# A change to a kernel

A Trainium2 kernel in raw Bass. Each change is traced through the code before it is run; then its result is given, and at the end why.

## The inputs

From the reference program:

~~~python
D_MODEL = 1024
BATCH = 1
SEQ = 512
DEPTH = 2
GRID_W = 64
CTX_LEN = 256
HEAD_DIM = 64
N_GROUPS = 4
MIX_WIDTH = D_MODEL
GROUP_WIDTH = MIX_WIDTH // N_GROUPS
GROUP_HEADS = GROUP_WIDTH // HEAD_DIM
Q_BLOCK = 128
ROPE_THETA = 10000.0
NORM_EPS = 1e-6
NEG_INF = -1e30
GQA_KV_HEADS = 2
MLA_Q_RANK = D_MODEL // 4
MLA_KV_RANK = D_MODEL // 8
MLA_NOPE_DIM = 64
MLA_ROPE_DIM = 32
MLA_V_DIM = GROUP_WIDTH // GROUP_HEADS
RWKV_DECAY_LORA = 64
RWKV_ICLR_LORA = 64
RWKV_GATE_LORA = 160
RWKV_GN_EPS = 64e-5
SWA_KV_HEADS = 2
WINDOW = 128
D_FF = 4 * D_MODEL
A_COLS = GROUP_WIDTH + 2 * GQA_KV_HEADS * HEAD_DIM
B_COLS = MLA_Q_RANK + MLA_KV_RANK + MLA_ROPE_DIM
C_COLS = 3 * GROUP_WIDTH + RWKV_DECAY_LORA + RWKV_ICLR_LORA + RWKV_GATE_LORA
D_COLS = GROUP_WIDTH + 2 * SWA_KV_HEADS * HEAD_DIM
IN_COLS = A_COLS + B_COLS + C_COLS + D_COLS
IN_CUTS = (A_COLS, A_COLS + B_COLS, A_COLS + B_COLS + C_COLS)
kernel_name = 'hybrid_parallel_group_flow_block'
~~~

The reference program's inputs, by name, type and shape:

~~~text
x: float32 [1, 512, 1024]
c: float32 [1, 1024]
ctx: float32 [1, 256, 1024]
c_ctx: float32 [1024]
w_mod: float32 [2, 1024, 6144]
b_mod: float32 [2, 6144]
g_pre_mix: float32 [2, 1024]
g_post_mix: float32 [2, 1024]
g_pre_mlp: float32 [2, 1024]
g_post_mlp: float32 [2, 1024]
w_in: float32 [2, 1024, 2496]
gqa_q_norm: float32 [2, 64]
gqa_k_norm: float32 [2, 64]
mla_q_norm: float32 [2, 256]
mla_kv_norm: float32 [2, 128]
mla_w_uq: float32 [2, 256, 384]
mla_w_ukv: float32 [2, 128, 512]
rwkv_mu: float32 [2, 1056]
rwkv_w0: float32 [2, 2, 256]
rwkv_w2: float32 [2, 2, 64, 256]
rwkv_a0: float32 [2, 2, 256]
rwkv_a2: float32 [2, 2, 64, 256]
rwkv_k_k: float32 [2, 2, 256]
rwkv_k_a: float32 [2, 2, 256]
rwkv_r_k: float32 [2, 4, 64]
rwkv_g2: float32 [2, 160, 256]
rwkv_ln_w: float32 [2, 256]
rwkv_ln_b: float32 [2, 256]
swa_sink: float32 [2, 4]
w_out: float32 [2, 1024, 1024]
w_mlp1: float32 [2, 1024, 4096]
w_mlp2: float32 [2, 4096, 1024]
~~~

## The kernel

This version passes the check below. Parts that the changes do not touch are left out, as marked.

~~~python
from contextlib import ExitStack
import concourse.bass as bass
from concourse import mybir
import numpy as np
ALU = mybir.AluOpType
ACT = mybir.ActivationFunctionType
AX = mybir.AxisListType
F32 = mybir.dt.float32
BF16 = mybir.dt.bfloat16
F32R = mybir.dt.float32r
ds = bass.ds
P = 128
DM = 1024
KT = DM // P
LAT = 512
# ... lines 16 to 18 left out
NB = NBL + NBC
# ... lines 20 to 23 left out
SLAB = 1024
# ... lines 25 to 41 left out
DECAY = 0.6065306597126334
CH = 64
LEVELS = (2, 4, 8, 16, 32)
NEG = -1e30
A_Q, A_K, A_V, D_Q, D_K, D_V, C_Q, C_KV = 0, 2, 3, 4, 6, 7, 8, 10
R_R, R_K, R_V, R_WA, R_GL, R_MISC = 11, 13, 15, 17, 18, 19
LAST = DEPTH - 1
OUT_ORDER = (0, 1, 2, 3, 6, 7, 4, 5)
# ... lines 50 to 60 left out
K_ID, K_ONES, K_BD, K_ROT64, K_ROT96 = range(5)
NKF = 5
M_AB, M_PAIR, M_STEP = 0, 256, 384
M_ID = M_STEP + 64 * len(LEVELS)
NKM = M_ID + 64
# ... lines 66 to 70 left out
W_SCAN, SCAN_HALF = 4608, 6400
ABR, AKR, AN, AV, TN, TT, ZZ, TOKS, XM = 0, 1024, 2048, 2560, 3072, 3584, 4096, 5120, 6144
RM, NS_ = TN, ABR
WORK = 18432
F_SLAB = NZ * TOK
F_WORK = F_SLAB + SLOTS * SLAB
FLAT = F_WORK + WORK
W_HI, W_LO, W_SPLIT = 0, KT * TOK, 14336
def backbone(nc, xT_d, cT_d, pcol_d, constf_d, constm_d, rope_d, wmask_d, wmod_d, win_d, wout_d, w1_d, w2_d,
             uq_d, ukv_d, w2a2_d, g2_d, ln_d, smask_d, out_d):
    with ExitStack() as ctx:
# ... lines 82 to 85 left out
        def sem(name):
            return ctx.enter_context(nc.semaphore(name))
# ... lines 88 to 90 left out
        zT, slab, work = flat[:, 0:F_SLAB], flat[:, F_SLAB:F_WORK], flat[:, F_WORK:FLAT]
        place["zT"], place["work"] = place["flat"], place["flat"] + 4 * F_WORK
        pcol = sb("pcol", DEPTH * NPC)
        kf = sb("kf", NKF * P)
        km = sb("km", NKM, BF16)
# ... lines 96 to 102 left out
        bon = sb("bon", NB * 4)
        dec = sb("dec", 8 * NB)
        eps = sb("eps", 1)
        ps = ctx.enter_context(nc.psum_tensor("ps", [P, 4096], F32))
# ... lines 107 to 120 left out
        next_row = zT[:, 2 * KT * TOK:2 * KT * TOK + 2048]
# ... lines 122 to 137 left out
        qa, qd = (zT[:, t * TOK:t * TOK + 2 * P].rearrange("p (r t) -> p r t", r=2) for t in (C_Q, C_Q + 1))
        over_sum = zT[:, C_Q * TOK + 2 * P:C_Q * TOK + 3 * P]
        vwin = zT[:, C_KV * TOK + 384:C_KV * TOK + 768]
        qb = wv(W_QT, 4, P)
        kwin = zT[:, C_KV * TOK:C_KV * TOK + 384]
# ... lines 143 to 151 left out
        part_hi, part_lo, part_h, part_mlp = (
            parts(name, over, at, KT * TOK)[:, :].rearrange("p (k t) -> p k t", k=KT)
            for name, over, at in (("part_hi", "work", W_HI), ("part_lo", "work", W_LO), ("part_h", "hT", 0),
                                   ("part_mlp", "zT", KT * TOK)))
        pre_hi, pre_lo = (part_hi, None, part_mlp), part_h
        o_hi, o_lo = part_hi, part_h
        h1_hi, h1_lo = part_hi, part_lo
        h1 = zv[:, 2 * KT:2 * KT + 2, :]
        yT = zv[:, 0:KT, :]
        sq = zv[:, KT:2 * KT, :]
        NS, RS, SUMS = 2048, 2560, 1024
# ... lines 163 to 169 stand in the diff
        vtok = zT[:, 8 * TOK:10 * TOK].rearrange("p (b f) -> p b f", b=NB)
        bonus_in = zv[:, R_K:R_K + 2, :]
        yrev = zT[:, R_K * TOK:(R_K + 2) * TOK].rearrange("p (b f) -> p b f", b=NB)
        w2a2, g2a, g2b = wv(W_W2A2, 1024), wv(W_G2A, 256), work[0:32, W_G2B:W_G2B + 256]
        smask = wv(W_SMASK, TOK)
        sg, aa, rn = wv(W_SG, 4, TOK), wv(W_A, 4, TOK), wv(W_RN, 4, TOK)
        def cells(half, off, *dims):
            return bass.AP(flat, 64 * max(half, 0) * FLAT + off, [[FLAT, P if half < 0 else 64], *dims])
        def bank(half, off, *dims):
            return bass.AP(ps, 64 * max(half, 0) * 4096 + off, [[4096, P if half < 0 else 64], *dims])
        C1 = [1, 64]
        RV, DI = F_SLAB, F_SLAB + 6 * 512
        CHD, RING = 15 * TOK, 15 * TOK + 2048
        HALF = [F_WORK + W_SCAN + x * SCAN_HALF for x in range(2)]
        ei = wv(W_RN, 4, TOK)
        FOUR = ((0, 0), (1, 1), (0, 1), (1, 0))
        FORWARD, BACKWARD = (4, 5, 0, 1, 2, 3), (5, 4, 3, 2, 1, 0)
        def blocks(s, x):
            return FORWARD[2 * s + x], BACKWARD[2 * s + x]
        def state(s, k):
            return RING + (4 * s + k) % 5 * 256
        def side(k, g):
# ... lines 192 to 198 stand in the diff
        s_tile = [sem(f"s_tile{q}") for q in range(SLOTS)]
        s_silu = sem("s_silu")
        s_modps = sem("s_modps")
        s_modrow = sem("s_modrow")
        s_modT = sem("s_modT")
# ... lines 204 to 214 left out
        s_h = sem("s_h")
        s_hlo = sem("s_hlo")
        s_xup = sem("s_xup")
        s_ev = sem("s_ev")
        s_ev2 = sem("s_ev2")
# ... lines 220 to 226 stand in the diff
        s_prec = sem("s_prec")
        s_psp = sem("s_psp")
        s_pn = sem("s_pn")
        s_pair = sem("s_pair")
        s_paire = sem("s_paire")
# ... lines 232 to 255 left out
        s_gate = sem("s_gate")
# ... lines 257 to 265 left out
        s_bonin = sem("s_bonin")
        s_bonps = sem("s_bonps")
        s_bon = sem("s_bon")
        def pair(name):
            return [sem(f"{name}{g}") for g in range(2)]
        s_aa = sem("s_aa")
        s_cs, s_ex, s_dec = sem("s_cs"), sem("s_ex"), sem("s_dec")
        s_D, s_DI, s_ake = pair("s_D"), pair("s_DI"), pair("s_ake")
        s_ab, s_abm, s_ak, s_akm = pair("s_ab"), pair("s_abm"), pair("s_ak"), pair("s_akm")
        s_tn, s_tt = pair("s_tn"), pair("s_tt")
# ... lines 276 to 288 stand in the diff
        s_ote = sem("s_ote")
        s_otl = sem("s_otl")
        s_out = sem("s_out")
        def scored(l, b0):
            return (NB * 12 + 4) * l + (12 * NBL + 2 if b0 else 0)
# ... lines 294 to 304 left out
        STEPS = 3
        B_CTX, B_IN, B_OUT = slice(4, 6), slice(1, 3), slice(0, 4, 3)
        ident2 = km[:, M_ID:M_ID + 64]
        def visit(l, s):
            return STEPS * l + s
# ... lines 310 to 340 left out
        def _(sp):
            sp.dma_start(cT[:, :], cT_d).then_inc(s_const, 16)
            sp.dma_start(pcol[:, :].rearrange("p (l n) -> p l n", l=DEPTH),
                         pcol_d.rearrange("l p n -> p l n")).then_inc(s_const, 16)
            sp.dma_start(kf[:, :], constf_d).then_inc(s_const, 16)
            used = [0]
            def stream(src, first, n):
                with sp.Fori(0, n // SLOTS) as i:
                    for q in range(SLOTS):
                        sp.wait_ge(s_used[q], 1 + used[0] + i)
                        sp.dma_start(slab[:, q * SLAB:(q + 1) * SLAB],
                                     src[ds(first + i * SLOTS + q, 1), :, :].rearrange("a p n -> (a p) n")
                                     ).then_inc(s_slab[q], 16)
                used[0] += n // SLOTS
            for l in range(DEPTH):
                if l == 0:
                    for k in range(KT):
# ... lines 358 to 367 stand in the diff
                    sp.wait_ge(s_R[x], 2 * visit(l, STEPS))
                for n in range(KT):
                    q = n % SLOTS
                    if n == 1:
                        sp.wait_ge(s_st, stepped(l, STEPS - 1) + 3)
                    sp.wait_ge(s_used[q], 1 + used[0] + n // SLOTS)
                    sp.dma_start(slab[:, q * SLAB:(q + 1) * SLAB], wout_d[l * KT + n, :, :]).then_inc(s_slab[q], 16)
                used[0] += KT // SLOTS
                stream(wmod_d, (MOD_FROM[l] + MOD_MIX) * SLOTS, MOD_TAIL * SLOTS)
                with sp.Fori(0, FFG) as i:
                    for half, src in ((0, w1_d), (1, w2_d)):
                        for k in range(KT):
                            q = k % SLOTS
                            sp.wait_ge(s_used[q], 1 + i * 4 + (used[0] + 2 * half + k // SLOTS))
                            sp.dma_start(slab[:, q * SLAB:(q + 1) * SLAB],
                                         src[ds(i * KT + (l * FFG * KT + k), 1), :, :].rearrange("a p n -> (a p) n")
                                         ).then_inc(s_slab[q], 16)
                used[0] += 4 * FFG
                if l < LAST:
                    sp.wait_ge(s_ev, 1 + 60 * (l + 1))
                    for k in range(2 * SLOTS):
                        sp.dma_start(early_next[k], wmod_d[(l + 1) * NMOD + k, :, :]).then_inc(s_mod[k // SLOTS], 16)
                    stream(wmod_d, (l + 1) * NMOD + 2 * SLOTS, 2 * SLOTS)
            for k in range(KT):
                sp.wait_ge(s_xup, DEPTH * 2 * KT - KT + k + 1)
                sp.dma_start(out_d[:, k, :], xv[:, k, 0:LAT]).then_inc(s_out, 16)
            sp.wait_ge(s_out, 16 * KT)
        @block.gpsimd
        def _(pool):
# ... lines 397 to 399 left out
            def split(q, fill, tile, hi_done=None):
                src = slab[:, q * SLAB:(q + 1) * SLAB]
                if hi_done is None:
# ... lines 403 to 405 left out
                    ch.link(pool.tensor_copy(whi[q % 2], src))
                else:
                    pool.wait_ge(s_whi, hi_done)
                pool.tensor_tensor(wlo[q % 2], src, whi[q % 2], ALU.subtract).then_inc(s_used[q], 1)
# ... lines 410 to 426 left out
            for l in range(DEPTH):
# ... lines 428 to 457 left out
                for i, (dst, src) in enumerate(((w2a2, w2a2_d[l]), (g2a, g2_d[l, :, 0:256]), (g2b, g2_d[l, 0:32, 256:512]),
                                                (smask, smask_d))):
                    pool.dma_start(dst, src).then_inc(s_rtab, 16)
# ... lines 461 to 492 left out
                for f in range(2):
                    pool.tensor_tensor(bonus_in[:, f, :], bonus_in[:, f, :], zv[:, R_R + f, :],
                                       ALU.mult).then_inc(s_bonin, 1)
# ... lines 496 to 504 left out
                for x in range(2):
                    pool.wait_ge(s_y[x], answered(l, STEPS))
# ... lines 507 to 510 left out
        def _(act):
            nc_ = nc.scalar
            def par(l, name, k=0):
                return pcol[:, l * NPC + PC[name] + k:l * NPC + PC[name] + k + 1]
# ... lines 515 to 517 left out
            def squares(l, which, src, first=0, last=KT):
                t = TOK if which == 0 or l < DEPTH - 1 else LAT
                for k in range(first, last):
# ... lines 521 to 528 left out
                    nc_.activation(sq[:, k, 0:t], src[:, k, 0:t], ACT.Square).then_inc(s_sq, 1)
            def root(n, nb):
                act.wait_ge(s_ssq, n + 1)
                nc_.activation(rcol[:, 0:nb], ps[:, NS:NS + nb] if narrow(n) else rcol[:, 0:nb], ACT.Sqrt,
                               scale=1.0 / DM,
# ... lines 534 to 541 left out
            for l in range(DEPTH):
                def mod_rows(done, n, bank_at, row, col):
                    act.wait_ge(done, n)
                    nc_.activation(row[:, col * 512:(col + 1) * 512], ps[:, bank_at * 512:(bank_at + 1) * 512],
                                   ACT.Copy).then_inc(s_modrow, 1)
# ... lines 547 to 565 left out
                for n, tile in enumerate(ORDER):
# ... lines 567 to 570 left out
                    nc_.activation(zv[:, tile, 0:t], ps[:, (q % 2) * 1024:(q % 2) * 1024 + t], ACT.Copy).then_inc(s_ev, 1)
# ... lines 572 to 579 left out
                for n in range(12):
                    if n == 2:
                        act.wait_ge(s_roped, 11 * l + 6)
                        nc_.activation(kB[64:96], zv[64:96, R_MISC, :].unsqueeze(1).to_broadcast([32, 4, TOK]),
                                       ACT.Copy).then_inc(s_krc, 1)
# ... lines 585 to 603 left out
                def queries(group, off):
                    if group == 1:
                        nc_.activation(qb[0:96], qB[0:96, :, ds(off, P)], ACT.Copy, scale=96.0 ** -0.5).then_inc(s_qb, 1)
                    else:
                        q, tile, done = ((qa, A_Q, s_qa), None, (qd, D_Q, s_qd))[group]
                        nc_.activation(q, zv[:, tile:tile + 2, ds(off, P)], ACT.Copy, scale=0.125).then_inc(done, 1)
                for group in range(3):
                    queries(group, 0)
                for n, b0 in streams(l):
# ... lines 613 to 625 left out
                    with act.Fori(0, n) as i:
                        at = i * 12 + heads0
                        done = i * 12 + turned0
                        def turned(h):
# ... lines 630 to 632 left out
                            nc_.activation(probT[:, h % 2, 0:w], ps[:, 2048:2048 + w], ACT.Copy).then_inc(s_pta, 1)
                        for p in range(6):
# ... lines 635 to 642 left out
                            nc_.activation(over_sum, ps[:, SPREAD_AT:SPREAD_AT + P], ACT.Copy).then_inc(s_spre, 1)
# ... lines 644 to 655 left out
                nc_.activation(zv[0:32, R_MISC, :], zv[0:32, R_MISC, :], ACT.Sigmoid).then_inc(s_gate, 1)
                for n in range(4):
                    nc_.activation(rn[:, n, :], zv[:, R_K + n % 2, :], ACT.Square, scale=par(l, "k_k", n)).then_inc(s_kkq, 1)
                mod_rows(s_used[SLOTS - 1], F_REST[l] + 4, 4, scan_rows, 0)
                for n in range(12):
                    if n == 7:
                        mod_rows(s_used[SLOTS - 1], F_REST[l] + 5, 4, scan_rows, 1)
                    if n == 2:
                        act.wait_ge(s_kks, l + 1)
                        nc_.activation(small[:, 0:48], ps[:, KS:KS + 48], ACT.Sqrt).then_inc(s_kkr, 1)
# ... lines 666 to 677 left out
                    elif n < 10:
                        ins = nc_.activation(sg[:, n - 6, :], ps[:, o:o + TOK], ACT.Sigmoid, bias=par(l, "w0", n - 6))
                    elif n == 10:
                        ins = nc_.activation(gtok[:, 0:4, :], ps[:, o:o + 1024].rearrange("p (b f) -> p b f", b=4), ACT.Copy)
                    else:
                        ins = nc_.activation(gtok[:, 4:6, :], ps[:, o:o + 512].rearrange("p (b f) -> p b f", b=2), ACT.Copy)
                    ins.then_inc(s_rpe, 1)
                mod_rows(s_used[SLOTS - 1], F_REST[l] + 6, 5, scan_rows, 2)
                for n in range(4):
                    act.wait_ge(s_cs, 4 * l + n + 1)
                    src = sg[:, n, :] if n >= 2 else cs[:, n, :]
                    end = CH - 1 if n < 2 else 0
                    nc_.activation(dec[:, 2 * NB * n:2 * NB * (n + 1)], src[:, end:TOK:CH], ACT.Exp,
                                   scale=-DECAY).then_inc(s_dec, 1)
                    nc_.activation(ei[:, n, :], src, ACT.Exp, scale=DECAY).then_inc(s_ex, 1)
                    act.wait_ge(s_dec, 4 * l + n + 1)
                    nc_.activation(cs[:, n, :], src, ACT.Exp, scale=-DECAY).then_inc(s_ex, 1)
                mod_rows(s_used[SLOTS - 1], F_REST[l] + 7, 4, scan_rows, 0)
                def masked_keys(s, x):
                    act.wait_ge(s_ak[x], visit(l, s) + 1)
                    nc_.activation(cells(-1, HALF[x] + AKR, [1, 1024]), ps[:, 2048 * x + 1024:2048 * x + 2048],
                                   ACT.Copy).then_inc(s_ake[x], 1)
                def outputs(s, x):
                    act.wait_ge(s_y[x], answered(l, s) + 1)
                    for g in range(2):
                        b = blocks(s, x)[g]
                        dst = mix[:, b, :] if g == 0 else yrev[:, b, :]
                        dst = dst.rearrange("p (f q i) -> p q f i", f=2, q=2)
                        o = 2048 * x + 256 + g * P
                        nc_.activation(dst[:, 0], bank(-1, o, [64, 2], C1), ACT.Copy)
                        for c in range(2):
                            ins = nc_.activation(dst[64 * c:64 * c + 64, 1], bank(1 - c, o + 512, [64, 2], C1), ACT.Copy)
# ... lines 710 to 713 left out
                    nc_.activation(var, var, ACT.Sqrt).then_inc(s_rt, 1)
                def out_part(f, t):
                    if f in (4, 5):
                        act.wait_ge(s_ot, 2 * l + 2)
                        src = ps[:, 2048 + (f % 2) * 1024:2048 + (f % 2) * 1024 + t]
# ... lines 719 to 724 stand in the diff
                    n = visit(l, s)
                    if s == 0:
                        masked_keys(s, 0)
                        masked_keys(s, 1)
                    for x in range(2):
# ... lines 730 to 758 stand in the diff
                                       ACT.Copy).then_inc(s_Ne[x], 1)
                    if s == STEPS - 1 and l < LAST:
                        group_root(B_CTX, 1)
                    for x in range(2):
                        if l < LAST or s:
                            outputs(s, x)
                        if s < STEPS - 1:
                            masked_keys(s + 1, x)
                for f in OUT_ORDER[4:6]:
                    out_part(f, t)
                group_root(B_IN, 2 - l)
                group_root(B_OUT, 3 - l)
                for f in OUT_ORDER[6:8]:
                    out_part(f, t)
                t = TOK if l < DEPTH - 1 else LAT
                with act.Fori(0, KT // SLOTS) as i:
                    for q in range(SLOTS):
                        act.wait_ge(s_tile[q], 1 + i + (TILES * l + T_OUT + 1))
                        src = ps[:, (q % 2) * 1024:(q % 2) * 1024 + t]
                        nc_.activation(zT[:, ds(i * (SLOTS * TOK) + (KT + q) * TOK, t)], src, ACT.Square).then_inc(s_sq, 1)
                        nc_.activation(zT[:, ds(i * (SLOTS * TOK) + q * TOK, t)], src, ACT.Copy).then_inc(s_ev, 1)
# ... lines 780 to 786 left out
                with act.Fori(0, FFG) as i:
                    for n in range(2, 2 * KT):
# ... lines 789 to 792 left out
                        nc_.activation(whi[q % 2], slab[:, q * SLAB:(q + 1) * SLAB], ACT.Copy).then_inc(s_whi, 1)
# ... lines 794 to 800 left out
        def _(dve):
# ... lines 802 to 811 left out
            V.tensor_reduce(pick[:, :].rearrange("p (i m) -> p i m", m=2),
                            bass.AP(kf, K_ID * P, [[NKF * P, P], [0, 64], [1, 2], [32, 4]]), AX.X, ALU.add).then_inc(s_silu, 1)
# ... lines 814 to 822 left out
            def token_sums(n, t):
# ... lines 824 to 827 left out
                V.tensor_reduce(rcol[:, 0:t // P], own, AX.X, ALU.add).then_inc(s_ssq, 1)
# ... lines 829 to 846 left out
            def normed_parts(l, which):
                for k in range(KT + 1):
# ... lines 849 to 854 left out
                    if k:
                        dve.wait_ge(s_h, 16 * l + 4 * which + k)
                        for s, a, b in segs(l, which == 2):
                            ins = V.scalar_tensor_tensor(out=pre_lo[:, k - 1, a:b], in0=hv[:, k - 1, a:b],
                                                         scalar=mods[:, l, 12 * which + k - 1, s:s + 1],
                                                         in1=pre_hi[which][:, k - 1, a:b],
                                                         op0=ALU.add, op1=ALU.subtract)
# ... lines 862 to 865 left out
            def post(l, which):
                t = TOK if l < DEPTH - 1 else LAT
                inverse_root(4 * l + which, t)
                for k in range(KT):
                    ch.link(V.tensor_tensor(yT[:, k, 0:t], yT[:, k, 0:t], rs[:, 0:t], ALU.mult))
                    for s, a, b in segs(l, True):
                        ins = V.scalar_tensor_tensor(out=xv[:, k, a:b], in0=yT[:, k, a:b],
                                                     scalar=gains[:, l, which, k, s:s + 1],
                                                     in1=xv[:, k, a:b], op0=ALU.mult, op1=ALU.add)
                    ins.then_inc(s_xup, 1)
            for l in range(DEPTH):
                V.tensor_scalar(omm[:, 0:9], pars(l, "mu", 9), -1.0, 1.0, ALU.mult, ALU.add)
                V.tensor_scalar(omm[:, 9:18], pars(l, "mu", 9), 0.5, None, ALU.mult)
                V.tensor_scalar(omm[:, 18:22], pars(l, "k_a", 4), -1.0, 1.0, ALU.mult, ALU.add)
# ... lines 880 to 889 left out
                    ch.link(V.tensor_copy(modT[:, at:at + 8 * MOD_FIRST], ps[:, COL_FIRST:COL_FIRST + 8 * MOD_FIRST]))
                    offsets(l, 0, 4 * MOD_FIRST)
                    ch.link(gain_of(l, 0))
                inverse(4 * l, TOK)
                if l:
# ... lines 895 to 901 stand in the diff
                for n, (tile, name) in enumerate(((A_Q, "q_norm"), (A_Q + 1, "q_norm"), (A_K, "k_norm"),
                                                  (C_Q, "cq_norm"), (C_KV, "ckv_norm"))):
                    if n == 0:
                        dve.wait_ge(s_prt, l + 1)
                        V.reciprocal(small[:, 0:48], small[:, 0:48]).then_inc(s_prec, 1)
                    dve.wait_ge(s_psp, 5 * l + n + 1)
                    r = ps[:, ASPREAD[n]:ASPREAD[n] + TOK]
# ... lines 909 to 915 stand in the diff
                    p = 96 if where != 64 else P
                    tab = 2 if where != 64 else 0
                    x = qB[0:p, tile, 0:LAT] if where == "q" else zv[0:p, tile, 0:LAT]
                    dst = zv[:, D_V, P:P + LAT] if tile == D_K and where == 64 else x
# ... lines 920 to 926 left out
                    V.tensor_tensor(dst, x, tmp, ALU.add).then_inc(s_roped, 1)
                dve.wait_ge(s_paire, 12 * (l + 1))
                columns(2, 0, 2, COL_PREP)
                for n, b0 in streams(l):
# ... lines 931 to 933 left out
                    def peak(h, at, i):
                        dve.wait_ge(s_S, 1 + at + (h + 1))
                        o = (h % 2) * 1024
                        src = ps[:, o:o + (640 if h >= 8 and win else nk * P)]
                        if h >= 8 and win:
                            ch.link(V.tensor_tensor(ps[:, o:o + 384], ps[:, o:o + 384],
                                                    work[:, ds(i * 384 + W_WMASK, 384)], ALU.add))
                        nm = small[:, h:h + 1]
                        ins = V.tensor_reduce(nm, src, AX.X, ALU.max, negate=True)
# ... lines 943 to 1054 left out
                squared = zT[:, C_KV * TOK:C_KV * TOK + 512].rearrange("p (b f) -> p b f", b=2)
                shift = zT[:, R_R * TOK:(R_R + 2) * TOK].rearrange("p (b f) -> p b f", b=NB)
                B_ALL, PAIR_ = slice(0, nbk), slice(0, 2)
                def sums(sl):
                    ch.link(V.tensor_tensor(yrev[:, sl], yrev[:, sl], mix[:, sl], ALU.add))
                    ch.link(V.tensor_reduce(by_head(means, sl), heads(yrev, sl), AX.X, ALU.add))
# ... lines 1061 to 1064 left out
                def variances(sl):
                    ch.link(V.tensor_reduce(by_head(spans, sl), heads(squared, PAIR_), AX.X, ALU.add))
                    V.tensor_scalar(by_head(spans, sl), by_head(spans, sl), 1.0 / 64, GN_EPS, ALU.mult,
                                    ALU.add).then_inc(s_rout, 1)
                def scaled(sl, roots):
# ... lines 1070 to 1073 left out
                    return V.tensor_tensor(mix[:, sl], yrev[:, sl], shift[:, sl], ALU.add)
                def out_rest(f):
                    dve.wait_ge(s_ote, KT * l + OUT_ORDER.index(f) + 1)
                    src = ps[:, 2048 + (f % 2) * 1024:2048 + (f % 2) * 1024 + nbk * P] if f in (4, 5) else hv[:, f, 0:nbk * P]
                    V.tensor_tensor(o_lo[:, f, 0:nbk * P], src, o_hi[:, f, 0:nbk * P], ALU.subtract).then_inc(s_otl, 1)
                for s in range(STEPS):
                    n = visit(l, s)
                    for x in range(2):
                        h, o = HALF[x], 2048 * x
                        dve.wait_ge(s_ab[x], n + 1)
                        ch.link(V.tensor_tensor(
                            cells(-1, h + TT, [256, 2], [64, 4], C1), bank(-1, o, [128, 2], [256, 4], C1),
                            bass.AP(km, M_PAIR, [[NKM, P], [64, 2], [0, 4], C1]), ALU.mult))
                        V.tensor_tensor(cells(-1, h + ABR, [256, 4], [1, 256]), bank(-1, o, [256, 4], [1, 256]),
                                        km[:, M_AB:M_AB + 256].unsqueeze(1).to_broadcast([P, 4, 256]),
                                        ALU.mult).then_inc(s_abm[x], 1)
                        ch.link(V.tensor_tensor(cells(-1, h + TT, [64, 8], C1), cells(-1, h + TT, [64, 8], C1),
                                                ident2.unsqueeze(1).to_broadcast([P, 8, 64]), ALU.add))
                        V.transpose(cells(-1, h + TN, [1, 512]), cells(-1, h + TT, [1, 512])).then_inc(s_tn[x], 1)
                    for j, half in enumerate(LEVELS):
# ... lines 1094 to 1112 stand in the diff
                                      ps[:, 2048 * x + 512:2048 * x + 1024]).then_inc(s_Zd[x], 1)
                    for x in range(2):
                        h, o = HALF[x], 2048 * x + 1024
                        dve.wait_ge(s_RM[x], n + 1)
                        dve.wait_ge(s_DI[x], n + 1)
                        for part, add in ((64, DI + x * 512), (0, RV + (2 * s + x) * 512)):
                            V.tensor_tensor(cells(-1, h + RM + part, [512, 2], [128, 4], C1),
                                            bank(-1, o + part, [512, 2], [128, 4], C1),
                                            cells(-1, add, [256, 2], [64, 4], C1), ALU.add).then_inc(s_R[x], 1)
                    if s == 0:
                        dve.wait_ge(s_bonin, 2 * (l + 1))
                        dve.wait_ge(s_bon, l + 1)
                        ch.link(V.tensor_tensor(heads(shift, B_ALL), heads(vtok, B_ALL), wide(bon, B_ALL), ALU.mult))
# ... lines 1126 to 1130 left out
                    for k in range(4 if s < STEPS - 1 else 3):
# ... lines 1132 to 1135 left out
                        add = cells(-1, HALF[x] + NS_, [384, 2], [1, 128]) if i == 0 else \
                            cells(-1, HALF[x] + NS_ + 128, [128, 2], [1, 128])
                        V.tensor_tensor(cells(-1, state(s, k + 1), [128, 2], [1, 128]),
                                        bank(-1, 2048 * x + 1024 + 512 * i, [128, 2], [1, 128]), add,
                                        ALU.add).then_inc(s_st, 1)
                        if s == 0 and k == 2:
                            dve.wait_ge(s_ln, 32 * (l + 1))
                            ch.link(V.tensor_tensor(shift[:, 0:nbk], shift[:, 0:nbk],
                                                    lnb.unsqueeze(1).to_broadcast([P, nbk, 256]), ALU.add))
# ... lines 1145 to 1151 left out
                        if s == STEPS - 1 and k:
                            for f in OUT_ORDER[2 * k - 2:2 * k]:
                                out_rest(f)
                dve.wait_ge(s_ye[0], answered(l, STEPS))
# ... lines 1156 to 1160 left out
                dve.wait_ge(s_ye[1], answered(l, STEPS))
# ... lines 1162 to 1183 left out
                with dve.Fori(0, FFG) as i:
# ... lines 1185 to 1192 left out
                    for k in range(KT):
                        dve.wait_ge(s_tile[k % SLOTS], 1 + i * 4 + (TILES * l + T_MLP + 2 + k // SLOTS + 1))
                        o = 2048 + (k % 2) * 1024
                        V.tensor_tensor(yT[:, k, 0:t], yT[:, k, 0:t], ps[:, o:o + t], ALU.add).then_inc(s_ev2, 1)
# ... lines 1197 to 1200 left out
        def _(pe):
            def mm(out, lhsT, rhs, start=True, stop=True):
                return pe.matmul(out, lhsT, rhs, start=start, stop=stop)
# ... lines 1204 to 1271 left out
            for l in range(DEPTH):
# ... lines 1273 to 1512 left out
                for n in range(12):
# ... lines 1514 to 1522 left out
                    elif n < 10:
                        if n == 2:
                            pe.wait_ge(s_gate, 2 * l + 1)
# ... lines 1526 to 1559 left out
                for s in range(STEPS):
# ... lines 1561 to 1566 left out
                    def against(s, x, src, o):
                        for g in range(2):
                            for f in range(2):
                                for p, c in FOUR:
# ... lines 1571 to 1573 left out
                                    ins = mm(bank(c, o + p * 512 + f * 256 + g * P, [1, 128]),
                                             src[64 * p:64 * p + 64, 2 * g + f, t:t + 64], cells(p, q, [r - q, 2], C1))
# ... lines 1576 to 1604 left out
                    def seen(x):
                        h, o = HALF[x], 2048 * x + 1536
                        pe.wait_ge(s_akm[x], n + 1)
                        for g in range(2):
                            for p in range(2):
                                for f in range(2):
                                    for c in range(2):
                                        ins = mm(bank(c, o + g * 256 + (2 * p + f) * 64, C1),
                                                 cells(c, h + AKR + p * 512 + f * 256 + g * P, C1),
                                                 values(s, x, g, c, p, f))
                        ins.then_inc(s_av[x], 1)
                    for j, half in enumerate(LEVELS):
# ... lines 1617 to 1631 stand in the diff
                                for f in range(2):
# ... lines 1633 to 1657 stand in the diff
                        pe.wait_ge(s_ane[x], n + 1)
                        for g in range(2):
                            for p in range(2):
                                for f in range(2):
                                    for c in range(2):
                                        q, r = h + ABR + p * 512 + f * 256 + g * P + 64, h + TOKS + g * 256 + f * P + p * 64
                                        ins = mm(bank(c, o + g * 512 + (2 * p + f) * P, [1, P]),
# ... lines 1665 to 1670 stand in the diff
                        pe.wait_ge(s_Zd[x], n + 1)
                        pe.wait_ge(s_ave[x], n + 1)
                        for g in range(2):
                            for f in range(2):
                                for c, p in FOUR:
                                    ins = mm(bank(p, o + c * 512 + g * 256 + f * P, [1, P]),
                                             cells(c, h + AN + g * 256 + f * P + p * 64, C1),
                                             cells(c, h + ZZ + g * 512 + (2 * p + f) * P, [1, P]))
                        ins.then_inc(s_RM[x], 1)
                    for x in range(2):
                        h, o = HALF[x], 2048 * x
                        for g in range(2):
                            for f in range(2):
                                for kind in range(2):
                                    for c, p in FOUR:
                                        k = h + TOKS + 512 + g * 256 + f * P + p * 64 if kind else \
                                            h + ZZ + g * 512 + (2 * p + f) * P + 64
                                        v = values(s, x, g, c, p, f) if kind else \
                                            cells(c, h + AV + g * 256 + (2 * p + f) * 64, C1)
                                        ins = mm(bank(p, o + c * 512 + g * P + f * 64, C1), cells(c, k, C1), v,
                                                 kind == 0, kind == 1)
                        ins.then_inc(s_N[x], 1)
                    def within(x):
                        h, o = HALF[x], 2048 * x + 256
                        for g in range(2):
                            for f in range(2):
                                for kind in range(2):
                                    for p, c in FOUR:
                                        k = h + AKR + p * 512 + f * 256 + g * P + 64 if kind else \
                                            h + ZZ + g * 512 + (2 * p + f) * P
                                        v = values(s, x, g, c, p, f) if kind else \
                                            cells(c, h + AV + g * 256 + (2 * p + f) * 64, C1)
                                        pe.matmul(bank(1 - c if p else c, o + p * 512 + g * P + f * 64, C1), cells(c, k, C1), v,
                                                  start=kind == 0 and g == 0 and f == 0, stop=False,
                                                  skip_group_check=True)
                    def outputs(x):
                        h, o = HALF[x], 2048 * x + 256
                        for g in range(2):
                            for f in range(2):
                                for p, c in FOUR:
                                    k = 2 * x + (c if g == 0 else 1 - c)
                                    ins = pe.matmul(bank(1 - c if p else c, o + p * 512 + g * P + f * 64, C1),
                                                    cells(p, h + RM + c * 512 + g * 256 + f * P, C1),
# ... lines 1714 to 1752 left out
                pe.wait_ge(s_ye[0], answered(l, STEPS))
                keep_clock(0, 6)
                def out_part(n, a, b, tiles):
                    o = n * 1024
                    for k in tiles:
                        if n == 0 and a == 0:
                            pe.wait_ge(s_otl, KT * l + 1 + OUT_ORDER.index(k))
                        w1, w2 = (w[n][:, k * P:(k + 1) * P] for w in (whi, wlo))
                        mm(ps[:, o + a:o + b], w1, o_hi[:, k, a:b], k == OUT_ORDER[0], False)
                        mm(ps[:, o + a:o + b], w1, o_lo[:, k, a:b], False, False)
                        ins = mm(ps[:, o + a:o + b], w2, o_hi[:, k, a:b], False, k == OUT_ORDER[-1])
                    return ins
                spans = ((0, LAT), (LAT, TOK)) if t == TOK else ((0, LAT),)
                for n in range(2):
                    pe.wait_ge(s_used[n], fills[0] + 2)
                    if n:
                        pe.wait_ge(s_ye[1], answered(l, STEPS))
# ... lines 1770 to 1811 left out
def constants():
    kf = np.zeros((NKF, P, P), np.float32)
    kf[K_ID] = np.eye(P)
    kf[K_ONES] = 1.0
# ... lines 1816 to 1836 left out
    km = np.zeros((P, NKM), np.float32)
    s, t = np.arange(P)[:, None] % CH, np.arange(CH)[None, :]
    for g in range(2):
        before = (lambda a, b: a < b) if g == 0 else (lambda a, b: a > b)
# ... lines 1841 to 1848 left out
    row = np.arange(P)[:, None]
# ... lines 1850 to 1852 left out
        at = b * P + key
# ... lines 1854 to 1858 left out
def kernel(**inputs):
# ... lines 1860 to 1884 left out
    kf, km, rope, wmask, smask = constants()
# ... lines 1886 to 1913 left out
~~~

## The check

Each version is built for the chip and then run in the instruction-level simulator with its race detector on. The run must end, and the outputs must be finite and agree with the reference within bounds. A version can fail by a data race, a semaphore race, a deadlock, NaN or inf, wrong values, a read of memory that it has not written, or a refusal by the build. The simulator fills memory that was never written with NaN and refuses most reads of bytes that still belong to an earlier tile.

## Change 1, to the kernel above

~~~diff
--- before.py
+++ after.py
@@ -163,7 +163,7 @@
         rs = ps[:, RS:RS + TOK]
         rcol = small[:, 80:80 + NB]
         AS, ASPREAD = 2900, (2048, 3072, 2048, 3072, 2048)
-        KS, BONUS = 3844, 2048 + 1024 + 256
+        KS, BONUS = 3844, 2048 + 512 + 256
         kd, gtok = wv(W_KD, 4, TOK), wv(W_G, NB, 256)
         lnw, lnb = wv(W_LN, 256), wv(W_LN + 256, 256)
         nkk, bh, cs = zv[:, 0:4, :], zv[:, 4:8, :], zv[:, 15:19, :]
@@ -192,7 +192,6 @@
             return g if k % 2 else 1 - g
         s_const = sem("s_const")
         s_x = sem("s_x")
-        s_maskraw = sem("s_maskraw")
         s_masks = sem("s_masks")
         s_slab = [sem(f"s_slab{q}") for q in range(SLOTS)]
         s_used = [sem(f"s_used{q}") for q in range(SLOTS)]
@@ -220,7 +219,7 @@
         s_h1 = sem("s_h1")
         s_dve = sem("s_dve")
         s_pool = sem("s_pool")
-        s_atab = sem("s_atab")
+        s_tables = sem("s_tables")
         s_psq = sem("s_psq")
         s_pss = sem("s_pss")
         s_prt = sem("s_prt")
@@ -276,13 +275,12 @@
         s_kt, s_ke = pair("s_kt"), pair("s_ke")
         s_an, s_ane = pair("s_an"), pair("s_ane")
         s_av, s_ave = pair("s_av"), pair("s_ave")
-        s_X, s_Xm, s_Tp = pair("s_X"), pair("s_Xm"), pair("s_Tp")
+        s_X, s_Xm, s_Tp, s_tr = pair("s_X"), pair("s_Xm"), pair("s_Tp"), pair("s_tr")
         s_Z, s_Za, s_Zd = pair("s_Z"), pair("s_Za"), pair("s_Zd")
         s_RM, s_R, s_N, s_Ne = pair("s_RM"), pair("s_R"), pair("s_N"), pair("s_Ne")
         s_c, s_st = sem("s_c"), sem("s_st")
         s_y, s_ye = pair("s_y"), pair("s_ye")
         s_whi = sem("s_whi")
-        s_seen = sem("s_seen")
         s_sawslab = sem("s_sawslab")
         s_rout = sem("s_rout")
         s_ot = sem("s_ot")
@@ -358,10 +356,10 @@
                         sp.dma_start(xv[:, k, :], xT_d[:, k, :]).then_inc(s_x, 16)
                     for k in range(MOD_FIRST * SLOTS):
                         sp.dma_start(early[k], wmod_d[k, :, :]).then_inc(s_mod[k // SLOTS], 16)
-                    sp.dma_start(zT[:, 0:NKM], constm_d).then_inc(s_maskraw, 16)
+                    sp.dma_start(zT[:, 0:NKM], constm_d).then_inc(s_tables, 16)
                 stream(win_d, l * NZ, LOOPED)
                 for dst, src in ((rope, rope_d), (wmask, wmask_d), (uq, uq_d[l]), (ukv, ukv_d[l])):
-                    sp.dma_start(dst, src).then_inc(s_atab, 16)
+                    sp.dma_start(dst, src).then_inc(s_tables, 16)
                 stream(win_d, l * NZ + LOOPED, NZ - LOOPED)
                 stream(wmod_d, MOD_FROM[l] * SLOTS, MOD_MIX * SLOTS)
                 for x in range(2):
@@ -719,6 +717,11 @@
                     else:
                         src = hv[:, f, 0:t]
                     nc_.activation(o_hi[:, f, 0:t], src, ACT.Copy).then_inc(s_ote, 1)
+                def transposed(n, j):
+                    for x in range(2):
+                        act.wait_ge(s_tr[x], 5 * n + j + 1)
+                        nc_.activation(cells(-1, HALF[x] + TT, [P, 2], [256, 2], [1, P]),
+                                       bank(-1, 2048 * x + 1280, [512, 2], [P, 2], [1, P]), ACT.Copy).then_inc(s_tt[x], 1)
                 nbk = NB if l < DEPTH - 1 else NBL
                 t = nbk * P
                 for s in range(STEPS):
@@ -730,29 +733,29 @@
                         act.wait_ge(s_kt[x], n + 1)
                         nc_.activation(cells(-1, HALF[x] + TOKS, [1, 1024]), ps[:, 2048 * x + 1024:2048 * x + 2048],
                                        ACT.Copy).then_inc(s_ke[x], 1)
-                    for x in range(2):
                         act.wait_ge(s_an[x], n + 1)
                         nc_.activation(cells(-1, HALF[x] + AN, [1, 512]), ps[:, 2048 * x + 512:2048 * x + 1024],
                                        ACT.Copy).then_inc(s_ane[x], 1)
-                    if s == 0:
-                        act.wait_ge(s_bonin, 2 * (l + 1))
-                        for f in range(2):
-                            ins = nc_.activation(bonus_in[:, f, :], bonus_in[:, f, :], ACT.Identity, scale=par(l, "r_k", f))
-                        ins.then_inc(s_gate, 1)
-                    for x in range(2):
-                        act.wait_ge(s_av[x], n + 1)
-                        nc_.activation(cells(-1, HALF[x] + AV, [1, 512]), ps[:, 2048 * x + 1536:2048 * x + 2048],
-                                       ACT.Copy).then_inc(s_ave[x], 1)
-                    if s == STEPS - 1:
-                        for f in OUT_ORDER[0:4]:
-                            out_part(f, t)
-                    if s == 0:
-                        act.wait_ge(s_bonps, l + 1)
-                        nc_.activation(bon[:, :], ps[:, BONUS:BONUS + NB * 4], ACT.Copy).then_inc(s_bon, 1)
+                    for j in range(len(LEVELS)):
+                        transposed(n, j)
+                        if s == 0 and j == 0:
+                            act.wait_ge(s_bonin, 2 * (l + 1))
+                            for f in range(2):
+                                ins = nc_.activation(bonus_in[:, f, :], bonus_in[:, f, :], ACT.Identity,
+                                                     scale=par(l, "r_k", f))
+                            ins.then_inc(s_gate, 1)
+                        if s == 0 and j == 2:
+                            act.wait_ge(s_bonps, l + 1)
+                            nc_.activation(bon[:, :], ps[:, BONUS:BONUS + NB * 4], ACT.Copy).then_inc(s_bon, 1)
+                        if s == STEPS - 1 and j < 4:
+                            out_part(OUT_ORDER[j], t)
                     for x in range(2):
                         act.wait_ge(s_Z[x], n + 1)
                         nc_.activation(cells(-1, HALF[x] + ZZ, [1, 512]), ps[:, 2048 * x:2048 * x + 512],
                                        ACT.Copy).then_inc(s_Za[x], 1)
+                        act.wait_ge(s_av[x], n + 1)
+                        nc_.activation(cells(-1, HALF[x] + AV, [1, 512]), ps[:, 2048 * x + 1536:2048 * x + 2048],
+                                       ACT.Copy).then_inc(s_ave[x], 1)
                     for x in range(2):
                         act.wait_ge(s_N[x], n + 1)
                         nc_.activation(cells(-1, HALF[x] + NS_, [1, 512]), bank(-1, 2048 * x, [512, 2], [1, 256]),
@@ -895,7 +898,7 @@
                     first_gains()
                 dve.wait_ge(s_rs, 4 * l + 1)
                 if l == 0:
-                    dve.wait_ge(s_maskraw, 16)
+                    dve.wait_ge(s_tables, 16)
                     V.tensor_copy(km[:, :], zT[:, 0:NKM]).then_inc(s_masks, 1)
                     first_gains()
                 normed_parts(l, 0)
@@ -909,7 +912,7 @@
                     for j in range(2 if tile == C_Q else 1):
                         V.scalar_tensor_tensor(out=zv[:, tile + j, :], in0=zv[:, tile + j, :], scalar=pars(l, name, 1, j),
                                                in1=r, op0=ALU.mult, op1=ALU.mult).then_inc(s_pn, 1)
-                dve.wait_ge(s_atab, 64 * (l + 1))
+                dve.wait_ge(s_tables, 16 + 64 * (l + 1))
                 for n, (where, tile) in enumerate(ROPES):
                     if n >= 7:
                         dve.wait_ge(s_paire, 12 * l + n - 4)
@@ -1094,19 +1097,17 @@
                         m = M_STEP + 64 * j
                         for x in range(2):
                             dve.wait_ge(s_X[x], 5 * n + j + 1)
-                            V.tensor_tensor(cells(-1, HALF[x] + XM, [128, 2], [32, 4], [1, 32]),
-                                            bank(-1, 2048 * x, [128, 2], [32, 4], [1, 32]),
-                                            bass.AP(km, m, [[NKM, P], [32, 2], [0, 4], [1, 32]]),
+                            V.tensor_tensor(cells(-1, HALF[x] + XM, [128, 2], [64, 2], C1),
+                                            bank(-1, 2048 * x, [512, 2], [64, 2], C1),
+                                            bass.AP(km, m, [[NKM, P], [0, 2], [0, 2], C1]),
                                             ALU.mult).then_inc(s_Xm[x], 1)
                         for x in range(2):
                             dve.wait_ge(s_Tp[x], 5 * n + j + 1)
-                            t = cells(-1, HALF[x] + TN, [256 + half, 2], [2 * half, 128 // half], [1, half])
-                            V.tensor_tensor(t, t, bank(-1, 2048 * x + 1024, [128, 2], [half, 128 // half], [1, half]),
-                                            ALU.add).then_inc(s_tn[x], 1)
-                            if j < len(LEVELS) - 1:
-                                dve.wait_ge(s_tn[x], 6 * n + j + 2)
-                                V.transpose(cells(-1, HALF[x] + TT, [1, 512]),
-                                            cells(-1, HALF[x] + TN, [1, 512])).then_inc(s_tt[x], 1)
+                            for p in range(2):
+                                t = cells(-1, HALF[x] + TN + p * P, [256 + half, 2], [2 * half, 64 // half], [1, half])
+                                ins = V.tensor_tensor(t, t, bank(-1, 2048 * x + 1024 + p * 512, [64, 2],
+                                                                 [half, 64 // half], [1, half]), ALU.add)
+                            ins.then_inc(s_tn[x], 1)
                     for x in range(2):
                         dve.wait_ge(s_Z[x], n + 1)
                         V.tensor_copy(cells(-1, HALF[x] + ZZ + 512, [1, 512]),
@@ -1617,15 +1618,37 @@
                         for x in range(2):
                             h, o = HALF[x], 2048 * x
                             pe.wait_ge(s_tn[x], 6 * n + j + 1)
+                            if j == 0:
+                                pe.wait_ge(s_ane[x], n + 1)
+                                pe.wait_ge(s_ke[x], n + 1)
+                            if s == 0 and j == 3 and x == 1:
+                                pe.wait_ge(s_bon, l + 1)
                             for g in range(2):
-                                for p in range(2):
-                                    for f in range(2):
-                                        for c in range(2):
-                                            ins = mm(bank(c, o + g * P + (2 * p + f) * 32, [1, 32]),
-                                                     cells(c, h + ABR + p * 512 + f * 256 + g * P, C1),
-                                                     cells(c, h + TN + g * (256 + half) + (2 * p + f) * 64,
-                                                           [2 * half, 32 // half], [1, half]))
+                                for f in range(2):
+                                    for p, c in FOUR:
+                                        ins = mm(bank(c ^ p, o + p * 512 + f * 64 + g * 32, [1, 32]),
+                                                 cells(c, h + ABR + p * 512 + f * 256 + g * P, C1),
+                                                 cells(c, h + TN + g * (256 + half) + (2 * p + f) * 64,
+                                                       [2 * half, 32 // half], [1, half]))
                             ins.then_inc(s_X[x], 1)
+                            for g in range(2):
+                                for f in range(2):
+                                    for p, c in FOUR:
+                                        ins = mm(bank(c ^ p, o + 1280 + p * 512 + g * P + f * 64, C1),
+                                                 cells(c, h + TN + g * 256 + (2 * p + f) * 64, C1),
+                                                 kf[64 * c:64 * c + 64, K_ID * P + 64 * c:K_ID * P + 64 * c + 64])
+                            ins.then_inc(s_tr[x], 1)
+                        for x in range(2):
+                            h, o = HALF[x], 2048 * x + 1024
+                            pe.wait_ge(s_Xm[x], 5 * n + j + 1)
+                            pe.wait_ge(s_tt[x], 5 * n + j + 1)
+                            for g in range(2):
+                                for f in range(2):
+                                    for p, c in FOUR:
+                                        ins = mm(bank(c, o + p * 512 + g * 64 + f * 32, [1, 32]),
+                                                 cells(c ^ p, h + TT + g * 256 + (2 * p + f) * 64, C1),
+                                                 cells(c ^ p, h + XM + p * P + f * 64 + g * 32, [1, 32]))
+                            ins.then_inc(s_Tp[x], 1)
                         if s == 0 and j == 2:
                             pe.wait_ge(s_gate, 2 * l + 2)
                             for b in range(NB):
@@ -1633,25 +1656,6 @@
                                     c = BONUS + b * 4 + 2 * f
                                     ins = mm(ps[:, c:c + P], bonus_in[:, f, b * P:(b + 1) * P], halves)
                             ins.then_inc(s_bonps, 1)
-                        for x in range(2):
-                            h, o = HALF[x], 2048 * x + 1024
-                            pe.wait_ge(s_Xm[x], 5 * n + j + 1)
-                            if j == 0:
-                                pe.wait_ge(s_ke[x], n + 1)
-                            else:
-                                pe.wait_ge(s_tt[x], 4 * n + j)
-                            if s == 0 and j == 2 and x == 1:
-                                pe.wait_ge(s_bon, l + 1)
-                            for g in range(2):
-                                for p in range(2):
-                                    for f in range(2):
-                                        for c in range(2):
-                                            ins = mm(bank(c, o + g * P + (2 * p + f) * 32, [1, 32]),
-                                                     cells(c, h + TT + g * 256 + (2 * p + f) * 64, C1),
-                                                     cells(c, h + XM + g * P + (2 * p + f) * 32, [1, 32]))
-                            ins.then_inc(s_Tp[x], 1)
-                            if j == 1:
-                                seen(x)
                     for x in range(2):
                         h, o = HALF[x], 2048 * x
                         pe.wait_ge(s_tn[x], 6 * n + 6)
@@ -1665,6 +1669,7 @@
                                                  cells(c, h + TN + g * 256 + (2 * p + f) * 64, C1),
                                                  cells(c, q, [r - q, 2], C1))
                         ins.then_inc(s_Z[x], 1)
+                        seen(x)
                     for x in range(2):
                         h, o = HALF[x], 2048 * x + 1024
                         pe.wait_ge(s_Za[x], n + 1)
~~~

### Trace

1. Hunks in order.
- `BONUS` moves from 3328 to 2048+512+256 = 2816.
- `s_maskraw` goes, and `s_atab` becomes `s_tables`, which also counts the `constm_d` load.
- The pair `s_tr` is added and `s_seen` removed.
- ACT gains `transposed`: PSUM 2048x+1280 into TT, incrementing `s_tt`.
- ACT's order of AN, bonus scaling, `bon`, `out_part` and AV changes.
- DVE waits on `s_tables` for 16 and 16+64(l+1).
- DVE's level loop has new XM and TN patterns and drops `V.transpose`.
- PE's level loop writes X, transposes and products to new banks and halves, and the bonus comes after the products.
- `seen(x)` moves behind Z.

2. Semaphore total: two removed, two added. `s_tr` counts 5 per visit. `s_tt` went from 4 to 5 per visit, and all its waits now read 5n+j+1. `s_tn` gets 1 from `V.transpose` and 5 from the adds, so 6n+6 before Z holds. No removed name is left in a printed line.

3. Can different increments meet `wait_ge(s_tables, 16)`? The first 16 is `constm_d`; rope, wmask, uq and ukv follow on the same queue, and queue order gives no completion order. The DMA page warns that partial increments of two DMAs mix. Between them stands `stream(win_d, l * NZ, LOOPED)`, where SP waits `s_used[q]` ≥ 1+i. With two or more trips, i=1 needs the splits of trip 0. Slot 2 reuses `whi[0]`, which needs PE to have consumed tile 0, hence `normed_parts(0, 0)`, which DVE issues after this wait and the copy of `km`. Then no later increment can be in flight. The value of `LOOPED` and the guard in `split` are left out; NZ is at least 20 tiles, and a `Fori` over `LOOPED // SLOTS` suggests several trips. The later waits are 80 = 16+64 and 144 = 16+128, the exact totals, with layer 1's loads behind layer 0's work.

4. X layout. PE writes half c^p at o + 512p + 64f + 32g. DVE reads `[512, 2], [64, 2], C1` (p, f, then 32g plus column) and writes XM + 128p + 64f + 32g. The mask `[0, 2], [0, 2], C1` yields 32g plus column. Its rows come from `np.arange(P)[:, None] % CH`, so swapping halves should not alter it, though the filling lines are left out. XM uses 6144..6399 and `SCAN_HALF` is 6400, so it fits exactly. Over c = 0,1 both halves are filled for each p.

5. Transpose. lhsT is the TN block of half c, rhs the 64×64 identity at `kf` rows 64c and columns 64c. Both operands start at partition 64c. Output is TNᵀ at half c^p, o+1280+512p+128g+64f. For x=0 that is 1280..1535 (bank 2) and 1792..2047 (bank 3). ACT reads `[512, 2], [P, 2], [1, P]` into TT + 128p + 256g, which equals 256g + (2p+f)64. All 512 columns get written.

6. Product. lhsT TT and rhs XM are both in half c^p, and the result TN·X goes to half c at o+1024+512p+64g+32f. DVE, for each p, takes TN + 128p + g(256+half) + 2·half·i and PSUM 64g + half·i. For half=2 there are 32 blocks: i=16 gives TN column 64, PSUM 32, which is f=1. For half=32 there are 2 blocks: i=1 gives TN 64, PSUM 32. These agree, and the operands have at most four dims.

7. Do two row tiles meet in one bank and quadrant, which the PSUM page calls a collision? For X, bank 0 half 0 takes row tile 0, bank 1 half 0 row 1, bank 0 half 1 row 1, bank 1 half 1 row 0. The transposes have the same pattern in banks 2 and 3. Each cell keeps the row tile that the transposes used there. Nothing collides.

8. Engines against each other, x=0, n=0, j=0. AN sits in bank 1 and the tokens in 2 and 3; PE waits `s_ane[x]` and `s_ke[x]` before X. ACT reads the transposes from 2 and 3; PE's product there waits `s_tt`. DVE reads X from banks 0 and 1 while PE writes only 2 and 3 or the other x. The product is read by DVE, and the next X/transpose waits `s_tn[x]` ≥ 6n+j+2. ACT has finished its bank reads by then, since the product needed `s_tt`. At j=4 the same chain leads into Z, behind `s_tn` ≥ 6n+6.

9. SBUF reuse. ACT overwrites TT at level j after `s_tr`. PE matmuls complete in order, so the level j−1 product has read TT. At j=0 `s_tn` came from `V.transpose`, so DVE's read of TT is over. DVE's add into TN follows `s_Tp`, hence both PE reads. XM is rewritten only after the next `s_X`, behind the previous product. The p=0 add carries no increment, but DVE is strict FIFO and the p=1 add signals last; the two touch disjoint columns.

10. Bonus. The last c is 2816+20+2 = 2838, ending at 2966, inside bank 5 (2560..3071). X of x=1 used bank 5 at j=2; DVE's read is done because the product waited `s_Xm[1]`. ACT copies `bon` after `s_bonps`, and PE's next write to bank 5 is X at j=3, x=1, guarded by `s_bon`. In between PE writes only banks 0 to 3, and DVE reads banks 6 and 7. The clearing of written bits hurts no open group, since each level matmul is a whole group.

11. Is there a cycle? ACT does transposed(0), scales after `s_bonin`, transposed(1), transposed(2), then waits `s_bonps`. PE's bonus needs `s_gate` 2l+2, already given at j=0, and the level-2 products, fed by transposed(2). Then `s_bon` releases PE. At s=2, `out_part` for tiles 0..3 has no wait. Pool's lines ahead of `s_bonin` and those for `s_akm` are left out; nothing printed makes them depend on AV.

12. AV now comes after Z(x). `seen` writes bank 3 or 7, whose product (`s_tn` 6n+6) and transposes (`s_tt` 5n+5) are evacuated. ACT copies Z then AV; RM waits `s_Za`, `s_Zd` and `s_ave` before banks 2 and 3, and N reads AV after that. PE order Z0, seen0, Z1, seen1 matches ACT's.

13. Earlier `out_part` at s=2 writes `o_hi` tiles 0..3 in work words 0..3071 after `s_tr` of both x. PE's reads of `kd` are then finished. Whether another engine still reads that range cannot be seen. The count of `s_ote` keeps its order.

14. Weighing. No certain fault appears. The riskiest access is ACT's read of the transposes in the banks that PE's product then writes, closed by `pe.wait_ge(s_tt[x], 5 * n + j + 1)`. The remaining doubt is the shared `s_tables`, resting on `LOOPED` having more than one trip, then the earlier `o_hi` writes. The forecast is a pass.

Verdict before the run: it passes the check (chance of passing: 77 in 100).

### Result

The version passed the check.

## Why change 1 passed

A near version failed with a data race:

~~~text
PsumBankConflict: PSUM bank conflict (core 0): PE WRITE(ps) and the earlier PE WRITE(ps) both use PSUM bank 0, partitions 0-31, and nothing orders them: the earlier instruction is PE instruction #2302 and engine PE is only synchronized with PE instructions through #2277. PSUM collision: two Tensor Engine matmuls from different row tiles (stationary operands at SBUF partitions 0 and 64, tiling mode 64x64) write the same PSUM bank quadrant (partitions 0-63 and 0-63) without ordering. The PE array runs different row tiles of one tiling mode concurrently; on trn2 this is NRT error 1004 (PSUM_COLLISION) at 4 or more fp32 columns per matmul and silently wrong sums at 1-2 columns.
[cut]
~~~

From that version to this one (the hunks that bear on the fault; 4 others are left out):

~~~diff
--- before.py
+++ after.py
@@ -721,6 +721,6 @@
                     for x in range(2):
                         act.wait_ge(s_tr[x], 5 * n + j + 1)
-                        nc_.activation(cells(-1, HALF[x] + TT, [1, 512]), ps[:, 2048 * x + 512:2048 * x + 1024],
-                                       ACT.Copy).then_inc(s_tt[x], 1)
+                        nc_.activation(cells(-1, HALF[x] + TT, [P, 2], [256, 2], [1, P]),
+                                       bank(-1, 2048 * x + 1280, [512, 2], [P, 2], [1, P]), ACT.Copy).then_inc(s_tt[x], 1)
                 nbk = NB if l < DEPTH - 1 else NBL
                 t = nbk * P
@@ -1101,13 +1098,15 @@
                         for x in range(2):
                             dve.wait_ge(s_X[x], 5 * n + j + 1)
-                            V.tensor_tensor(cells(-1, HALF[x] + XM, [128, 2], [32, 4], [1, 32]),
-                                            bank(-1, 2048 * x, [128, 2], [32, 4], [1, 32]),
-                                            bass.AP(km, m, [[NKM, P], [32, 2], [0, 4], [1, 32]]),
+                            V.tensor_tensor(cells(-1, HALF[x] + XM, [128, 2], [64, 2], C1),
+                                            bank(-1, 2048 * x, [512, 2], [64, 2], C1),
+                                            bass.AP(km, m, [[NKM, P], [0, 2], [0, 2], C1]),
                                             ALU.mult).then_inc(s_Xm[x], 1)
                         for x in range(2):
                             dve.wait_ge(s_Tp[x], 5 * n + j + 1)
-                            t = cells(-1, HALF[x] + TN, [256 + half, 2], [2 * half, 128 // half], [1, half])
-                            V.tensor_tensor(t, t, bank(-1, 2048 * x + 1024, [128, 2], [half, 128 // half], [1, half]),
-                                            ALU.add).then_inc(s_tn[x], 1)
+                            for p in range(2):
+                                t = cells(-1, HALF[x] + TN + p * P, [256 + half, 2], [2 * half, 64 // half], [1, half])
+                                ins = V.tensor_tensor(t, t, bank(-1, 2048 * x + 1024 + p * 512, [64, 2],
+                                                                 [half, 64 // half], [1, half]), ALU.add)
+                            ins.then_inc(s_tn[x], 1)
                     for x in range(2):
                         dve.wait_ge(s_Z[x], n + 1)
@@ -1620,21 +1619,35 @@
                             h, o = HALF[x], 2048 * x
                             pe.wait_ge(s_tn[x], 6 * n + j + 1)
+                            if j == 0:
+                                pe.wait_ge(s_ane[x], n + 1)
+                                pe.wait_ge(s_ke[x], n + 1)
+                            if s == 0 and j == 3 and x == 1:
+                                pe.wait_ge(s_bon, l + 1)
                             for g in range(2):
                                 for f in range(2):
                                     for p, c in FOUR:
-                                        ins = mm(bank(c ^ p, o + g * P + (2 * p + f) * 32, [1, 32]),
+                                        ins = mm(bank(c ^ p, o + p * 512 + f * 64 + g * 32, [1, 32]),
                                                  cells(c, h + ABR + p * 512 + f * 256 + g * P, C1),
                                                  cells(c, h + TN + g * (256 + half) + (2 * p + f) * 64,
                                                        [2 * half, 32 // half], [1, half]))
                             ins.then_inc(s_X[x], 1)
-                            if j == 0:
-                                pe.wait_ge(s_ane[x], n + 1)
                             for g in range(2):
                                 for f in range(2):
                                     for p, c in FOUR:
-                                        at = g * 256 + (2 * p + f) * 64
-                                        ins = mm(bank(c ^ p, o + 512 + at, C1), cells(c, h + TN + at, C1),
+                                        ins = mm(bank(c ^ p, o + 1280 + p * 512 + g * P + f * 64, C1),
+                                                 cells(c, h + TN + g * 256 + (2 * p + f) * 64, C1),
                                                  kf[64 * c:64 * c + 64, K_ID * P + 64 * c:K_ID * P + 64 * c + 64])
                             ins.then_inc(s_tr[x], 1)
+                        for x in range(2):
+                            h, o = HALF[x], 2048 * x + 1024
+                            pe.wait_ge(s_Xm[x], 5 * n + j + 1)
+                            pe.wait_ge(s_tt[x], 5 * n + j + 1)
+                            for g in range(2):
+                                for f in range(2):
+                                    for p, c in FOUR:
+                                        ins = mm(bank(c, o + p * 512 + g * 64 + f * 32, [1, 32]),
+                                                 cells(c ^ p, h + TT + g * 256 + (2 * p + f) * 64, C1),
+                                                 cells(c ^ p, h + XM + p * P + f * 64 + g * 32, [1, 32]))
+                            ins.then_inc(s_Tp[x], 1)
                         if s == 0 and j == 2:
                             pe.wait_ge(s_gate, 2 * l + 2)
@@ -1644,21 +1657,4 @@
                                     ins = mm(ps[:, c:c + P], bonus_in[:, f, b * P:(b + 1) * P], halves)
                             ins.then_inc(s_bonps, 1)
-                        for x in range(2):
-                            h, o = HALF[x], 2048 * x + 1024
-                            pe.wait_ge(s_Xm[x], 5 * n + j + 1)
-                            if j == 0:
-                                pe.wait_ge(s_ke[x], n + 1)
-                            pe.wait_ge(s_tt[x], 5 * n + j + 1)
-                            if s == 0 and j == 2 and x == 1:
-                                pe.wait_ge(s_bon, l + 1)
-                            for g in range(2):
-                                for f in range(2):
-                                    for p, c in FOUR:
-                                        ins = mm(bank(c, o + g * P + (2 * p + f) * 32, [1, 32]),
-                                                 cells(c ^ p, h + TT + g * 256 + (2 * p + f) * 64, C1),
-                                                 cells(c ^ p, h + XM + g * P + (2 * p + f) * 32, [1, 32]))
-                            ins.then_inc(s_Tp[x], 1)
-                            if j == 1:
-                                seen(x)
                     for x in range(2):
                         h, o = HALF[x], 2048 * x
~~~

The easiest place to break was the PE write of X. Its output half is `c ^ p`, while its operands sit in half `c`. For half 0, `(p, c)` = (0,0) comes from row tile 0 and (1,1) from row tile 64, and `FOUR` issues them one after the other.

The rule is in both the PSUM skill page and the message: different row tiles of one tiling mode may not write one bank and quadrant unordered.

The near version wrote X at `o + g * P + (2 * p + f) * 32`, all in bank 0 for x=0. The message names bank 0, partitions 0-31, and stationary operands at 0 and 64. Likely the X matmuls; it does not name the lines.

The passing line is `bank(c ^ p, o + p * 512 + f * 64 + g * 32, [1, 32])`. It puts p=0 in bank 0 and p=1 in bank 1, so each bank half gets one row tile. DVE follows with `[512, 2], [64, 2], C1`.

The near version's transposes (bank 1) and products (bank 2) had the same mix. Here they are split by `p * 512` over banks 2 and 3, with matching row tiles. The products reuse those banks only after `pe.wait_ge(s_tt[x], 5 * n + j + 1)`. The widened X layout also puts x=1, p=1 in bank 5, where this version has the bonus sums, guarded by `pe.wait_ge(s_bon, l + 1)`.

The trace in hindsight. The forecast was right. Step 7 decided it: it listed row tile, bank and half for X, transposes and products, the very property the near version lacked. The recount agrees, as do 1280..1535 and 1792..2047 in step 5 and 2838 and 2966 in step 10. Step 3 rested on the unprinted `LOOPED` and the left-out guard in `split`; step 4 on unprinted mask filling; step 11 on left-out Pool lines; step 13 on the unprinted `parts` element size and the place of `kd`. The pass settles these doubts for the simulator's check only: no race on `s_tables` or on the earlier `o_hi` writes was reported. The chip was not run.

To carry over. When a matmul's output half is decoupled from its operands' half, tabulate row tile, bank and output half for every `(p, c)`, and check that no bank and quadrant receives two row tiles of one tiling mode without ordering.
